# A change to a kernel

A Trainium2 kernel in Tile. Each change is traced through the code before it is run; then its result is given, and at the end why.

## The inputs

From the reference program:

~~~python
D_MODEL = 2048
BATCH = 1
SEQ = 1024
DEPTH = 1
GRID_W = 64
PLE_DIM = 256
D_ATTN = 1024
N_HEADS = 8
N_KV_HEADS = 2
HEAD_DIM = D_ATTN // N_HEADS
ROPE_THETA = 10000.0
Q_BLOCK = 128
D_SSM = 1024
SSM_GROUP = 16
N_SSM_GROUPS = D_SSM // SSM_GROUP
SSM_STATE = 64
DT_MIN = 0.001
DT_MAX = 0.1
D_MIX = D_ATTN + D_SSM
D_KV = N_KV_HEADS * HEAD_DIM
IN_SPLITS = (D_ATTN, D_KV, D_KV, D_ATTN, D_SSM, D_SSM)
D_IN = sum(IN_SPLITS)
EPS = 1e-6
kernel_name = "hybrid_gqa_axialrope_bis5_block"
~~~

The reference program's inputs, by name, type and shape:

~~~text
x: float32 [1, 1024, 2048]
p: float32 [1, 1, 1024, 256]
norm_mix: float32 [1, 2048]
w_in: float32 [1, 2048, 4608]
q_norm: float32 [1, 128]
k_norm: float32 [1, 128]
ssm_a_re: float32 [1, 2, 64, 64]
ssm_a_im: float32 [1, 2, 64, 64]
ssm_log_dt: float32 [1, 2, 64]
ssm_b_re: float32 [1, 2, 64, 64, 16]
ssm_b_im: float32 [1, 2, 64, 64, 16]
ssm_c_re: float32 [1, 2, 64, 16, 64]
ssm_c_im: float32 [1, 2, 64, 16, 64]
ssm_d: float32 [1, 1024]
w_glu: float32 [1, 1024, 2048]
b_glu: float32 [1, 2048]
w_out: float32 [1, 2048, 2048]
norm_ple: float32 [1, 2048]
w_ple_gate: float32 [1, 2048, 2048]
w_ple_proj: float32 [1, 256, 2048]
norm_final: float32 [2048]
~~~

## The kernel

This version passes the check below. Parts that the changes do not touch are left out, as marked.

~~~python
import math
from contextlib import ExitStack
import concourse.bass as bass
import concourse.tile as tile
from concourse import mybir
from concourse.masks import make_identity
from concourse._compat import with_exitstack
F32 = mybir.dt.float32
F32R = mybir.dt.float32r
I32 = mybir.dt.int32
ALU = mybir.AluOpType
AF = mybir.ActivationFunctionType
AX = mybir.AxisListType
SEQ = 1024
DM = 2048
KD = 16
# ... lines 17 to 20 left out
NG = 64
# ... lines 22 to 33 left out
class Lazy:
    def __init__(self, make):
        self.make, self.t = make, None
    def get(self):
        if self.t is None:
# ... lines 39 to 42 left out
def ssm_params(nc, pool, are, aim, ldt, sgn, prm_a, prm_b):
# ... lines 44 to 50 left out
    def tt(a, b, op, out=None, eng=nc.vector):
        out = new() if out is None else out
# ... lines 53 to 56 left out
    def ts(a, s1, op0, s2=None, op1=None, out=None):
        out = new() if out is None else out
        if s2 is None:
# ... lines 60 to 63 left out
    def stt(a, s, b, op0, op1, out=None):
        out = new() if out is None else out
# ... lines 66 to 69 left out
    def horner(x, coefs):
        acc = ts(x, coefs[-1], ALU.mult)
        for c in coefs[-2::-1]:
            acc = stt(acc, c, x, ALU.add, ALU.mult)
        return acc
# ... lines 75 to 98 left out
    def copy(out, a, eng=nc.vector):
        ops.append(lambda: eng.tensor_copy(g(out), g(a)))
    def power(re, im, k, rot):
        pl = nc.gpsimd
        n = 1 << k
        if k == 0:
            ops.append(lambda: pl.memset(prm_a[:, :, re], 1.0))
            ops.append(lambda: pl.memset(prm_a[:, :, im], 0.0))
            for c, r in ((re, 0), (im, 1)):
                copy(prm_a[:, :, c + 1], rot[:, r], pl)
            return
        sh = (128, NG, n)
        src = [prm_a[:, :, c : c + n] for c in (re, im)]
# ... lines 112 to 114 left out
        for o, x, op in ((0, 0, ALU.subtract), (1, 1, ALU.add)):
            tt(src[0], by[x], ALU.mult, t[0], pl)
            tt(src[1], by[1 - x], ALU.mult, t[1], pl)
# ... lines 118 to 132 left out
    half = ts(k, 0.5, ALU.mult)
    d = tt(half, rnd(half), ALU.subtract)
# ... lines 135 to 144 left out
    for _ in range(3):
        ph = cmul(ph, ph)
    rot = pair()
    copy(rot[:, 0], ph[:, 0])
    ts(ph[:, 1], sgn, ALU.mult, out=rot[:, 1])
    conj = pair()
    copy(conj[:, 0], ph[:, 0])
# ... lines 152 to 180 left out
    for n in range(T + 1):
        if n < T:
            for part, t in ((fw, T - 1 - n), (bw, n)):
                copy(cols(part, P_W + t, 8), e[part])
        if n > 0:
            c = cmul(e, conj)
            for part, t in ((fw, T - n), (bw, n - 1)):
                copy(cols(part, P_E + 8 + t, 8), c[part])
# ... lines 189 to 195 left out
class Kernel:
    NBIG = 33
    BUFS = {
        "W": 2, "tab": 1, "E": 1, "WT": 1, "r1": 1, "r2": 1, "vr": 1, "z": 1,
        "tz": 2, "tq": 2, "zz": 1, "t4": 1,
    }
    XRAW = ("tz", "tq", "zz", "t4")
# ... lines 203 to 205 left out
    def __init__(self, ctx, tc, ins, out):
        self.tc, self.nc, self.ctx = tc, tc.nc, ctx
        self.i, self.out = ins, out
        def pool(name, **kw):
            return ctx.enter_context(tc.tile_pool(name=name, **kw))
# ... lines 211 to 214 left out
        self.ps = pool("ps", bufs=1, space=bass.MemoryType.PSUM)
        self.dr = pool("dr", bufs=1, space=bass.MemoryType.DRAM)
        self.ncyc = 0
        self.bgs, self.fq, self.nt, self.paced = [], [], 0, False
    def bg(self, gen):
        self.bgs.append(gen)
    def tick(self):
# ... lines 222 to 227 left out
        if self.fq and self.fq[0][0] <= self.nt and (not self.paced or self.nt % 5 != 4):
# ... lines 229 to 232 left out
    def b4(self, name, shape=(128, SEQ), dt=F32):
        return self.big.tile(list(shape), dt, name=name, tag="big")
    def t2k(self, tag, shape=(128, 512), dt=F32):
        pool = self.sm if tag in self.XRAW else self.sp
        return pool.tile(list(shape), dt, name=tag, tag=tag, bufs=self.BUFS[tag])
    def cyc(self, tags=CYCLE):
        self.ncyc += 1
        return self.t2k(tags[(self.ncyc - 1) % len(tags)])
    def psA(self, name):
        return self.ps.tile([128, SEQ], F32, name=name, tag="A", bufs=2)
    def psC(self, name, shape=(128, 512)):
        return self.ps.tile(list(shape), F32, name=name, tag="C", bufs=4)
    @staticmethod
    def half(h):
        return slice(512 * h, 512 * h + 512)
    def split(self, H, L, src, scale=None):
        nc = self.nc
        if scale is None:
            nc.scalar.copy(H, src)
            nc.vector.tensor_tensor(L, src, H.bitcast(F32), ALU.subtract)
        else:
            nc.scalar.activation(H, src, AF.Copy, scale=scale)
            nc.vector.scalar_tensor_tensor(L, src, scale, H.bitcast(F32), ALU.mult, ALU.subtract)
    def split_pool(self, H, L, src):
        nc = self.nc
        nc.gpsimd.tensor_copy(H, src)
        nc.gpsimd.tensor_tensor(L, src, H.bitcast(F32), ALU.subtract)
    def rsqrt(self, ss, n, out, ev=None):
        nc = self.nc
        m = ss.shape[-1]
        w = self.t2k("tq", (128, 3, NH * T))
        v, r, t = w[:, 0, :m], w[:, 1, :m], w[:, 2, :m]
        if ev is None:
# ... lines 266 to 271 left out
        nc.vector.tensor_tensor(t, r, r, ALU.mult)
        nc.vector.tensor_tensor(t, t, v, ALU.mult)
        nc.vector.tensor_scalar(t, t, -0.5, 1.5, ALU.mult, ALU.add)
        nc.vector.tensor_tensor(out, r, t, ALU.mult)
    def colsum(self, sqs):
        pc = self.psC("cs")
        for i, sq in enumerate(sqs):
            for b in range(4):
                c, s = 4 * i + b, slice(128 * b, 128 * b + 128)
                self.nc.tensor.matmul(pc[:, c : c + 1], sq[:, s], self.ones[:, 0:1], start=True, stop=True)
        return pc[:, 0 : 4 * len(sqs)]
    def spread(self, cols):
        dg = self.t2k("tq", (128, 4, 128))
        for b in range(4):
            self.nc.vector.tensor_scalar(dg[:, b], self.ident, cols[:, b : b + 1], None, ALU.mult)
        return dg.rearrange("p b c -> p (b c)")
    def rows(self, dg):
        pc = self.psC("bc")
        self.nc.tensor.matmul(pc, self.ones, dg, start=True, stop=True)
        return pc
    def w_plan(self):
        q = []
        def tile_(w, nk):
            q.extend((w[:, 128 * j : 128 * min(j + 4, nk)], min(4, nk - j)) for j in range(0, nk, 4))
        w_in = self.i["w_in"]
        first = self.order[:2]
        for j in range(4):
            for kind, n in first:
                q.append((w_in[self.COL[kind] + n, :, self.half(j)], 4))
        for kind, n in self.order[2:]:
            tile_(w_in[self.COL[kind] + n], KD)
# ... lines 303 to 309 stand in the diff
        self.wi = 0
    def w_dma(self):
        src, k = self.wq[len(self.w_raw)]
        raw = self.wp.tile([128, 512], F32, name="wraw", tag="wraw", bufs=3)
        self.nc.sync.dma_start(raw[:, : k * 128], src)
        self.w_raw.append(raw)
    def w_split(self):
        n = len(self.w_hl)
        k = self.wq[n][1]
        H = self.wp.tile([128, 4, 128], F32R, name="wH", tag="wH", bufs=4)
        L = self.wp.tile([128, 4, 128], F32R, name="wL", tag="wL", bufs=4)
        self.split(H[:, :k], L[:, :k], self.w_raw[n].rearrange("p (k m) -> p k m", m=128)[:, :k])
        self.w_raw[n] = None
        self.w_hl.append((H, L))
    def w_next(self):
        n = self.wi
        while len(self.w_raw) < min(n + self.W_DMA + 1, self.w_end):
            while len(self.w_hl) < len(self.w_raw) - 2:
                self.w_split()
            self.w_dma()
        while len(self.w_hl) < min(n + self.W_SPLIT + 1, self.w_end):
            self.w_split()
        self.wi += 1
        r = self.w_hl[n]
        self.w_hl[n] = None
        return r
    def sw_plan(self):
        self.su = []
        for w, pairs, k0 in (
# ... lines 339 to 344 stand in the diff
        self.sr, self.shl, self.sg = {}, {}, 0
    def sw_dma(self, u, blocks):
        if u < len(self.su):
            for j in blocks:
                r = self.bk.tile([128, 512], F32, name="sraw", tag="sraw", bufs=6)
                self.nc.sync.dma_start(r, self.su[u][j])
                self.sr[u, j] = r
    def sw_sum(self, u, o, a, b, op):
        if o not in self.sr and isinstance(o[1], str):
            self.sr[o] = self.wp.tile([128, 512], F32, name="wraw", tag="wraw", bufs=3)
        eng = self.nc.vector if 18 <= u < 23 else self.nc.gpsimd
        eng.tensor_tensor(self.sr[o], self.sr[a], self.sr[b], op)
    def sw_prep(self, g):
        u, i = divmod(g, 7)
        if u >= len(self.su):
            return
        A11, A12, A21, A22, S1, S2 = ((u, j) for j in (0, 1, 2, 3, "s1", "s2"))
        src = (A11, A12, S2, A11, S1, A12, A22)[i]
        H = self.wp.tile([128, 4, 128], F32R, name="wH", tag="wH", bufs=4)
        L = self.wp.tile([128, 4, 128], F32R, name="wL", tag="wL", bufs=4)
        raw = self.sr[src].rearrange("p (k m) -> p k m", m=128)
        hp = self.ps.tile([128, 4, 128], F32, name="hp", tag="A", bufs=2)
        self.nc.scalar.copy(H, raw)
        self.nc.scalar.copy(hp, H.bitcast(F32))
        self.nc.vector.tensor_tensor(L, raw, hp, ALU.subtract)
        self.shl[g] = (H, L)
        if i == 0:
            self.sw_sum(u, S1, A21, A22, ALU.add)
            self.sw_sum(u, S2, S1, A11, ALU.subtract)
        elif i == 1:
            self.sw_sum(u, A11, A11, A21, ALU.subtract)
            del self.sr[A21]
        elif i == 2:
            self.sw_sum(u, A12, A12, S2, ALU.subtract)
            del self.sr[S2]
        elif i == 3:
            del self.sr[A11]
            self.sw_dma(u + 1, (0, 1))
        elif i == 4:
            del self.sr[S1]
        elif i == 5:
# ... lines 386 to 396 left out
    def consts(self):
# ... lines 398 to 401 left out
        self.g_ple = self.vec[:, 16:32]
        self.g_fin = self.vec[:, 32:48]
        self.b_glu = self.vec[:, 48:64]
        self.g_q = self.vec[:, 64:65]
        self.g_k = self.vec[:, 65:66]
        self.ident = c.tile([128, 128], F32, name="ident")
        make_identity(nc, self.ident)
        self.ones = c.tile([128, 128], F32, name="ones")
        nc.gpsimd.memset(self.ones, 1.0)
        self.dT = c.tile([64, NG], F32, name="dT")
        self.rope_t = c.tile([128, 2, 64], F32, name="rope_t")
        self.Bm = []
        for j in range(2):
            t = c.tile([128, 2, 2, 48], F32, name=f"Bm{j}")
            nc.gpsimd.memset(t, 0.0)
            self.Bm.append(t)
        self.rq = c.tile([128, NH * T], F32, name="rq")
        self.rqs = c.tile([128, NH * T], F32, name="rqs")
        self.rk = c.tile([128, T], F32, name="rk")
        self.ev = c.tile([128, T], F32, name="ev")
        self.xsq = c.tile([128, SEQ], F32, name="xsq")
    def scratch(self):
        def d(name, shape=(128, SEQ)):
            return self.dr.tile(list(shape), F32, name=name)
        self.d_u = [d(f"d_u{n}", (T, 128, C)) for n in range(8)]
        self.d_y = [d(f"d_y{n}", (T, 128, C)) for n in range(8)]
        self.d_ga = [d(f"d_ga{n}") for n in range(8)]
        self.d_gs = [d(f"d_gs{n}") for n in range(8)]
        self.d_q = [d(f"d_q{n}") for n in range(NH)]
        self.d_k = [d(f"d_k{n}") for n in range(NKV)]
        self.d_v = [d(f"d_v{n}") for n in range(NKV)]
        self.d_o = [d(f"d_o{n}") for n in range(NH)]
        self.d_y2 = [d(f"d_y2_{n}") for n in range(8)]
# ... lines 435 to 441 stand in the diff
        if k >= KD:
            return
        xt = self.xp.tile([128, SEQ], F32, name="xraw", tag="xraw", bufs=5)
        for s in [self.half(0), self.half(1)] if k == 0 else [slice(0, SEQ)]:
            self.nc.sync.dma_start(xt[:, s], self.i["xT"][k][:, s])
        self.xraw.append(xt)
    def x_split(self, k):
        H = self.b4(f"hH{k}", dt=F32R)
        L = self.b4(f"hL{k}", dt=F32R)
        self.hH.append(H)
        self.hL.append(L)
        for s in [self.half(0), self.half(1)] if k == 0 else [slice(0, SEQ)]:
            self.split(H[:, s], L[:, s], self.xraw[k][:, s], self.g_mix[:, k : k + 1])
    def x_sq(self, k):
        nc = self.nc
        xt = self.xraw[k]
        self.xraw[k] = None
        if k == 0:
            nc.scalar.activation(self.xsq, xt, AF.Square)
            return
        sq = self.xp.tile([128, SEQ], F32, name="xq", tag="xq", bufs=2)
        nc.scalar.activation(sq, xt, AF.Square)
        nc.vector.tensor_tensor(self.xsq, self.xsq, sq, ALU.add)
    def x_rstd(self):
        self.rstd = self.xsq
        pc = self.colsum([self.xsq[:, self.half(h)] for h in range(2)])
        yield
        self.rsqrt(pc, DM, self.rk)
        self.nc.vector.tensor_scalar(self.ev, pc, EPS / DM, EPS * EPS, ALU.mult, ALU.add)
        dg = [self.spread(self.rk[:, 4 * h : 4 * h + 4]) for h in range(2)]
        for _ in range(4):
            yield
        for h in range(2):
            r = self.rows(dg[h])
            self.nc.vector.tensor_copy(self.xsq[:, self.half(h)], r)
        yield
    def mm_k(self, ps, w, kk, k):
# ... lines 479 to 481 left out
        for h in range(2):
            s = self.half(h)
            nc.tensor.matmul(ps[h], H[:, kk, :], rH[:, s], start=(k == 0), stop=False)
            nc.tensor.matmul(ps[h], H[:, kk, :], rL[:, s], start=False, stop=False)
        for h in range(2):
            nc.tensor.matmul(ps[h], L[:, kk, :], rH[:, self.half(h)], start=False, stop=(k == KD - 1))
# ... lines 488 to 490 left out
    def inproj(self, kind, n, ps=None):
        ps = self.psA2(f"z{kind}{n}") if ps is None else ps
        for k in range(KD):
# ... lines 494 to 497 left out
        self.bg(getattr(self, "fin_" + kind)(n, ps))
    def evac(self, ps, h):
        z = self.t2k("tz")
        self.nc.vector.tensor_tensor(z, ps[h], self.rstd[:, self.half(h)], ALU.mult)
        return z, self.half(h)
# ... lines 503 to 520 left out
    def fin_v(self, j, ps):
        nc = self.nc
        zs = [self.evac(ps, h) for h in range(2)]
        for _ in range(8):
            yield
        os_ = []
        for z, s in zs:
# ... lines 528 to 530 left out
            o = self.t2k("tq")
            nc.scalar.copy(o, pc)
# ... lines 533 to 543 left out
    def rope(self, z, dst):
# ... lines 545 to 547 left out
        t2 = self.t2k("t4", (128, SEQ))
# ... lines 549 to 551 left out
        for _ in range(4):
            yield
        for h in range(2):
            s = self.half(h)
# ... lines 556 to 563 left out
    def evac_qk(self, ps, g):
        nc = self.nc
        z = self.t2k("zz", (128, SEQ))
        sq = [self.t2k("tq") for _ in range(2)]
        for h in range(2):
            nc.scalar.activation(z[:, self.half(h)], ps[h], AF.Copy, scale=g)
# ... lines 570 to 572 left out
    def fin_q(self, j, ps):
# ... lines 574 to 578 left out
        for _ in range(7):
# ... lines 580 to 590 left out
    def fin_k(self, j, ps):
        nc = self.nc
        z, sq = self.evac_qk(ps, self.g_k)
        for _ in range(7):
# ... lines 595 to 599 left out
        for _ in range(9):
            yield
        for h in range(2):
            s = self.half(h)
# ... lines 604 to 607 left out
    def params(self, pool):
        nc = self.nc
        src = {}
        for k in ("a_re", "a_im", "ldt"):
            src[k] = pool.tile([128, NG], F32, name=k)
            nc.sync.dma_start(src[k], self.i[k])
# ... lines 614 to 622 left out
        for n, op in enumerate(
            ssm_params(nc, pool, src["a_re"], src["a_im"], src["ldt"], sgn, prm_a, prm_b)
        ):
            if op == "table a":
                nc.sync.dma_start(self.d_pa, prm_a)
                for _ in range(12):
                    yield
            elif op == "table b":
# ... lines 631 to 645 left out
    def ssm_outer(self, dst, xr, xi, p1, p2):
        gp = self.nc.gpsimd
# ... lines 648 to 650 left out
        for out, x, pw in ((d, xr, p1), (tmp, xi, p2)):
            gp.tensor_tensor(out, x[:, :, None, :].to_broadcast(sh), pw[:, :, :, None].to_broadcast(sh), ALU.mult)
        gp.tensor_tensor(d, d, tmp, ALU.add)
    def ssm_E(self, b, pa, pb, bc):
        nc, gp, sm = self.nc, self.nc.gpsimd, self.sp
# ... lines 656 to 658 left out
        for out, x, c in ((bb, 0, P_C + 1), (bt, 1, P_C)):
            gp.tensor_tensor(
# ... lines 661 to 665 left out
        gp.tensor_tensor(bb, bb, bt, ALU.add)
        Bm = self.Bm[b % 2]
        src = bb.rearrange("p g r h -> p r g h")
        nc.scalar.copy(Bm[0:64, :, :, 0:16], src[0:64])
        nc.scalar.copy(Bm[64:128, :, :, 32:48], src[64:128])
        E = self.t2k("E", (128, 2, 2, 128))
        self.ssm_outer(E, bb[:, :, 0], bb[:, :, 1], pb[:, :, P_E + 8 : P_E + 24], pb[:, :, P_E : P_E + 16])
        return E
    def ssm_W(self, b, pa, pb, bc):
        sm, nc = self.sp, self.nc
        W = self.t2k("W", (128, 2, 2, 128))
        self.ssm_outer(W, bc[:, :, 2], bc[:, :, 3], pb[:, :, P_W : P_W + 16], pb[:, :, P_W + 8 : P_W + 24])
        tab = self.t2k("tab", (128, 2, 2, C))
# ... lines 679 to 686 left out
        for g in range(2):
            nc.scalar.activation(d0[:, g], self.ones, AF.Copy, scale=pa[:, g, P_RHO : P_RHO + 1])
        return W, tab, d0
    def ssm_WT(self, E):
# ... lines 691 to 695 left out
        WT = self.t2k("WT", (128, 2, 2, 128))
        nc.scalar.copy(WT, tr)
# ... lines 698 to 704 left out
    def ssm(self):
# ... lines 706 to 713 left out
        for _ in range(9):
            yield
        WT = self.ssm_WT(E)
        for _ in range(3):
# ... lines 718 to 723 left out
        for b in range(nb):
# ... lines 725 to 736 left out
            t1, t2, vr, z = (self.t2k(tag, sh) for tag in ("r1", "r2", "vr", "z"))
# ... lines 738 to 768 left out
            nc.scalar.copy(ks[0:16, :, 0 : T - 1, :], kp[0:16, :, 0 : T - 1, :])
            nc.scalar.copy(ks[32:48, :, 1:T, :], kp[32:48, :, 1:T, :])
# ... lines 771 to 774 left out
            u1, u2 = self.t2k("r1", sh), self.t2k("r2", sh)
            nc.vector.tensor_tensor(f4(u1), f4(z), cs, ALU.mult)
            nc.vector.tensor_tensor(f4(u2), f4(z), sn, ALU.mult)
            S = self.t2k("vr", sh)
            nc.vector.tensor_tensor(S[:, 0], u1[:, 0], u2[:, 1], ALU.subtract)
            nc.vector.tensor_tensor(S[:, 1], u1[:, 1], u2[:, 0], ALU.add)
# ... lines 781 to 787 left out
            for _ in range(2):
# ... lines 789 to 791 left out
            for g in range(2):
                src = kd[:, g, :]
                nc.sync.dma_start(M[:, g, :], bass.AP(kd.tensor, src.offset, [[16, T], [480, 16], [1, 128]]))
            for _ in range(2):
# ... lines 796 to 816 left out
            nc.scalar.copy(ys, Y)
# ... lines 818 to 824 left out
    def load_split(self, name, src, raw, pool=False):
        H, L = self.b4(name + "H", dt=F32R), self.b4(name + "L", dt=F32R)
        raw = self.t2k(raw, (128, SEQ))
        self.nc.sync.dma_start(raw, src)
        yield
        for h in range(2):
            yield
            s = self.half(h)
# ... lines 833 to 841 left out
    def attn_scores(self, b):
# ... lines 843 to 846 left out
        S = self.psA(f"S{h}_{t}")
        qs = slice(C * t, C * t + C)
        for n in range(2):
            s = self.half(n)
            nc.tensor.matmul(S[:, s], qH[:, qs], kH[:, s], start=True, stop=False)
            nc.tensor.matmul(S[:, s], qH[:, qs], kL[:, s], start=False, stop=False)
        for n in range(2):
            s = self.half(n)
# ... lines 855 to 862 left out
    def attn_exp(self, S, mx, col):
        P = self.b4(f"P{col}")
        self.nc.scalar.activation(
            P, S, AF.Exp, bias=mx[:, 1:2], scale=self.rqs[:, col : col + 1], accum_out=mx[:, 2:3]
        )
        return P, mx
    def attn_norm(self, P, mx):
        nc = self.nc
        nc.scalar.activation(P[:, 512:1024], P[:, 512:1024], AF.Copy, scale=mx[:, 3:4])
        nc.vector.tensor_scalar(P[:, 0:512], P[:, 0:512], mx[:, 3:4], None, ALU.mult)
    def attn_tr(self, P, PT, bi):
        nc = self.nc
        for hf in range(2):
            pc = self.psC("ptr", (128, 4, 128))
            for b in range(4):
                nc.tensor.transpose(pc[:, b], P[:, 512 * hf + 128 * b : 512 * hf + 128 * b + 128], self.ident)
            H, L = PT[hf]
            o = slice(128 * bi, 128 * bi + 128)
            nc.scalar.copy(H[:, :, o], pc)
            nc.vector.tensor_tensor(L[:, :, o], pc, H[:, :, o].bitcast(F32), ALU.subtract)
    def attn_pv(self, o, PT, h, hf):
        nc = self.nc
        vH, vL = self.att[f"v{h // REP}"]
        H, L = PT[hf]
        for k in range(4):
            kt = 4 * hf + k
            ks = slice(128 * kt, 128 * kt + 128)
            nc.tensor.matmul(o, vH[:, ks], H[:, k], start=(kt == 0), stop=False)
            nc.tensor.matmul(o, vH[:, ks], L[:, k], start=False, stop=False)
            nc.tensor.matmul(o, vL[:, ks], H[:, k], start=False, stop=(kt == 7))
# ... lines 893 to 906 left out
    def attention(self):
# ... lines 908 to 910 left out
        for b in range(NB + 4):
            if b < NB:
                h, t = b // T, b % T
                if t == 1 and h + 1 < NH:
                    self.bg(self.attn_next(h + 1))
# ... lines 916 to 923 left out
            if 0 <= c < NB:
                if c % 2 == 0:
                    PT[c // 2] = [
                        (self.b4("PTH", (128, 4, 256), F32R), self.b4("PTL", (128, 4, 256), F32R)) for _ in range(2)
# ... lines 928 to 939 left out
                self.attn_pv(self.o_ps, PT[c // 2], h, c % 2)
                if c % 2 == 1:
                    del PT[c // 2]
                    ga = self.att[f"ga{h}"]
                    s = slice(256 * pr, 256 * pr + 256)
                    nc.vector.tensor_tensor(ga[:, s], self.o_ps, ga[:, s], ALU.mult)
                    if pr == 3:
                        nc.sync.dma_start(self.d_o[h], ga)
            self.tick()
    def hl(self, name):
        return self.b4(name, (128, 2, 512), F32R)
    def put(self, X, key, src, gain=None, pool=False, wait=6):
        x = self.hl("st")
        self.nc.sync.dma_start(x[:, 1].bitcast(F32), src)
        self.fq.append((self.nt + wait, X, key, x, gain, pool))
    def fill(self, X, key, x, gain, pool):
        if pool:
            self.split_pool(x[:, 0], x[:, 1], x[:, 1].bitcast(F32))
        else:
            self.split(x[:, 0], x[:, 1], x[:, 1].bitcast(F32), gain)
        X[key] = (x[:, 0], x[:, 1])
    def y_prep(self, js, tiles):
        nc = self.nc
        for t, j in zip(tiles, js):
            nc.sync.dma_start(t.rearrange("p (t c) -> p t c", t=8), self.d_y[j].rearrange("t f c -> f t c"))
        for _ in range(5):
            yield
        for t in tiles:
            nc.scalar.activation(t, t, AF.Gelu_apprx_tanh)
        yield
        yield
# ... lines 971 to 977 stand in the diff
        for k in range(4):
            two = four()
            for i in range(2):
                for t, s_ in zip(two[i], src_parts(src[k + 4 * i], len(two[i]))):
# ... lines 982 to 987 stand in the diff
            gp.tensor_tensor(b[1], b[3], b[1], ALU.subtract)
            yield
            gp.tensor_tensor(b[3], b[3], b[0], ALU.subtract)
            yield
            gp.tensor_tensor(b[2], b[2], b[3], ALU.subtract)
            for _ in range(lag):
                yield
            for i in range(2):
                for t, d_ in zip(two[i], src_parts(self.d_t[s][k][i], len(two[i]))):
                    self.nc.sync.dma_start(d_, t)
    def four_cyc(self):
        return [[self.cyc(), self.cyc()] for _ in range(2)]
    def four_sm(self):
        return [[self.t2k(tag, (128, SEQ))] for tag in ("zz", "t4")]
    def put_product(self, X, i, s, src, share=False, **kw):
        for k in range(4):
            a = {
                0: src[k][:, 0:512],
                1: src[k + 4][:, 0:512],
                2: self.d_t[s][k][1][:, 512:1024],
                3: self.d_t[s][k][0][:, 512:1024],
                4: self.d_t[s][k][0][:, 0:512],
                5: src[k + 4][:, 512:1024],
                6: self.d_t[s][k][1][:, 0:512],
# ... lines 1012 to 1017 stand in the diff
        for i in range(7):
            H, L = self.sw_next()
            ps = self.psC("pr")
            for k in range(4):
                while (i, k) not in X:
                    assert self.fq
                    self.tick()
                x = X[i, k]
                nc.tensor.matmul(ps, H[:, k], x[0], start=(k == 0), stop=False)
                nc.tensor.matmul(ps, H[:, k], x[1], start=False, stop=False)
                nc.tensor.matmul(ps, L[:, k], x[0], start=False, stop=(k == 3))
                self.tick()
            thread.send(ps)
            if i == 3 and nxt is not None:
                next(nxt)
            hook(i)
    def later(self, n, *dmas):
        for _ in range(n):
            yield
        for dst, src in dmas:
            self.nc.sync.dma_start(dst, src)
    def u_glu(self, n):
        nc = self.nc
        h0, h1 = self.half(0), self.half(1)
        bv, bg = self.b_glu[:, n : n + 1], self.b_glu[:, n + 8 : n + 9]
        def v(x):
            return x.rearrange("p (t c) -> p t c", t=4)
        def rev(x):
            return v(x)[:, ::-1, :]
        gs = self.bk.tile([128, SEQ], F32, name="cx", tag="cx", bufs=4)
        nc.sync.dma_start(gs, self.d_gs[n])
        ps = yield
        u1 = self.t2k("tz")
        nc.scalar.copy(u1, ps)
        ps = yield
        v0 = self.t2k("tq")
        nc.vector.scalar_tensor_tensor(v0, ps, bv, u1, ALU.add, ALU.add)
        nc.gpsimd.tensor_tensor(v(v0), v(v0), rev(gs[:, h0]), ALU.mult)
        ps = yield
        nc.vector.tensor_tensor(u1, ps, u1, ALU.add)
        ps = yield
        u2 = self.t2k("tz")
        nc.vector.tensor_tensor(u2, ps, u1, ALU.add)
        ps = yield
        g1 = self.t2k("tq")
        nc.vector.tensor_tensor(g1, ps, u2, ALU.add)
        nc.vector.scalar_tensor_tensor(u1, ps, bv, u1, ALU.add, ALU.add)
        def half_1():
            yield
            nc.scalar.activation(g1, g1, AF.Sigmoid, bias=bg)
            yield
            nc.gpsimd.tensor_tensor(v(g1), v(g1), rev(gs[:, h1]), ALU.mult)
            for _ in range(5):
                yield
            nc.vector.tensor_tensor(v(gs[:, h1]), rev(u1), rev(g1), ALU.mult)
        def half_0():
            yield
            nc.scalar.activation(u2, u2, AF.Sigmoid, bias=bg)
            yield
            yield
            nc.vector.tensor_tensor(v(gs[:, h0]), rev(v0), rev(u2), ALU.mult)
            for _ in range(5):
                yield
            nc.sync.dma_start(self.d_ms[n], gs)
        self.bg(half_1())
        ps = yield
        nc.vector.tensor_tensor(u1, ps, u1, ALU.add)
        ps = yield
        nc.vector.tensor_tensor(u2, ps, u2, ALU.add)
        self.bg(half_0())
        yield
    def u_out(self, m, src, dst, sq):
        nc = self.nc
        h0, h1 = self.half(0), self.half(1)
        r = []
        for j in range(2):
            t = self.bk.tile([128, SEQ], F32, name="cx", tag="cx", bufs=4)
            nc.sync.dma_start(t, src[2 * m + j])
# ... lines 1096 to 1098 left out
        def done(x, h, ps):
            self.bg(close(x, h, ps))
        def close(x, h, ps):
            for _ in range(3):
# ... lines 1103 to 1105 left out
                return
            yield
            yield
            acc = self.xsq[:, h]
            if m == 0 and x is r[0 if h is h0 else 1]:
                nc.scalar.activation(acc, x[:, h], AF.Square)
            else:
                s2 = self.t2k("tq")
                nc.scalar.activation(s2, x[:, h], AF.Square)
                yield
                nc.gpsimd.tensor_tensor(acc, acc, s2, ALU.add)
        ps = yield
        u1 = self.t2k("tz")
        nc.scalar.copy(u1, ps)
        add(r[0], h0, u1)
        ps = yield
        done(r[0], h0, ps)
        ps = yield
        nc.vector.tensor_tensor(u1, ps, u1, ALU.add)
        ps = yield
        u2 = self.t2k("tz")
        nc.vector.tensor_tensor(u2, ps, u1, ALU.add)
        add(r[1], h1, u2)
        add(r[1], h0, u2)
        ps = yield
        nc.vector.tensor_tensor(u1, ps, u1, ALU.add)
        add(r[0], h1, u1)
        done(r[1], h1, ps)
        ps = yield
        done(r[0], h1, ps)
        self.bg(self.later(8, (dst[2 * m], r[0])))
        ps = yield
# ... lines 1138 to 1144 stand in the diff
                H, L = self.w_next()
            while k not in xs:
                assert self.bgs or self.fq
                self.tick()
            x = xs[k]
            nc.tensor.matmul(ps, H[:, k % 4], x[0], start=(k == 0), stop=False)
            nc.tensor.matmul(ps, H[:, k % 4], x[1], start=False, stop=False)
# ... lines 1152 to 1174 stand in the diff
            nc.scalar.activation(self.rk[:, 0:1], self.ones[:, 0:1], AF.Sqrt)
        nc.vector.tensor_tensor(t, pp, t, ALU.mult)
        eng = nc.vector if last else nc.gpsimd
        eng.tensor_tensor(hp, ho, t, ALU.add)
        if last:
            self.last_sq = self.t2k("tq")
            nc.scalar.activation(self.last_sq, hp, AF.Square)
            return
        yield
        if n == 0:
            nc.scalar.activation(acc, hp, AF.Square)
        else:
            s2 = self.t2k("tq")
            nc.scalar.activation(s2, hp, AF.Square)
            nc.gpsimd.tensor_tensor(acc, acc, s2, ALU.add)
        if hf == 1 and n % 3 == 2:
            nc.scalar.activation(hp, hp, AF.Copy, scale=self.g_fin[:, n : n + 1])
    def finish(self, hf, hs, acc):
        nc = self.nc
        if hf == 0:
            for _ in range(5):
                yield
        pc = self.colsum([acc])
        if hf == 1:
            part = self.t2k("tq", (128, 4))
            nc.vector.tensor_scalar(part, pc, 1.0, None, ALU.mult)
            pc = self.colsum([self.last_sq])
            nc.vector.tensor_tensor(part, pc, part, ALU.add)
            pc = part
        yield
        yield
        self.rsqrt(pc, DM, self.rk[:, 0:4])
        dg = self.spread(self.rk[:, 0:4])
        for _ in range(5):
            yield
        r = self.rows(dg)
        nc.scalar.copy(acc, r)
        for n in range(16):
            g = self.g_fin[:, n : n + 1]
            if hf == 1 and n % 3 == 2:
                nc.gpsimd.tensor_tensor(hs[n], hs[n], acc, ALU.mult)
            else:
                nc.vector.scalar_tensor_tensor(hs[n], hs[n], g, r if hf == 1 else acc, ALU.mult, ALU.mult)
            if hf == 0:
                self.bg(self.later(4, (self.out[n][:, self.half(hf)], hs[n])))
                yield
                yield
                continue
            eng = nc.scalar if n % 2 else nc.sync
            eng.dma_start(self.out[n][:, self.half(hf)], hs[n])
    def p_load(self, hf, pT):
        raw = []
        for k in range(2):
            t = self.bk.tile([128, 512], F32, name="cx", tag="cx", bufs=4)
            self.nc.sync.dma_start(t, self.i["pT"][k][:, self.half(hf)])
            raw.append(t)
        yield
        yield
        for k in range(2):
            H, L = (self.bk.tile([128, 512], F32R, name="sraw", tag="sraw", bufs=6) for _ in range(2))
            self.split(H, L, raw[k])
            pT[k] = (H, L)
# ... lines 1237 to 1268 stand in the diff
        xT = [self.i["xT"][n] for n in range(KD)]
        stages = [
# ... lines 1271 to 1280 stand in the diff
            def hook(i):
                if n == 0 and i == 0:
# ... lines 1283 to 1320 stand in the diff
        [("k", 0), ("k", 1), ("v", 0), ("v", 1)] + [("q", j) for j in range(NH)],
        [("ga", j) for j in range(8)] + [("gs", j) for j in range(4)],
    ):
        order += [_a, _b]
    order += [("gs", j) for j in range(4, 8)]
    def run(self):
        self.hH, self.hL, self.xraw, self.att = [], [], [], {}
        self.consts()
        self.scratch()
        self.w_plan()
        self.sw_plan()
        first = [self.psA2("zf0"), self.psA2("zf1")]
        xpool = self.tc.tile_pool(name="xp", bufs=1)
        self.xp = xpool.__enter__()
        self.w_dma()
        self.x_dma(0)
        self.w_dma()
        self.x_dma(1)
        self.x_dma(2)
        self.x_dma(3)
        self.w_split()
        self.x_split(0)
        self.w_split()
        self.x_split(1)
        self.x_sq(0)
        for k in range(KD):
            if k % 4 == 0:
                w = [self.w_next(), self.w_next()]
            for n in range(2):
                self.mm_k(first[n], w[n], k % 4, k)
            self.x_dma(k + 4)
            if k + 2 < KD:
                self.x_split(k + 2)
            if k + 1 < KD:
# ... lines 1355 to 1362 left out
        for k in range(KD):
# ... lines 1364 to 1366 left out
            if k == 10:
                self.bg(params)
            if k == 1:
                self.bg(self.x_rstd())
            if k == 8:
                for n in range(2):
                    self.bg(getattr(self, "fin_" + self.order[n][0])(self.order[n][1], first[n]))
            self.tick()
        self.bg(getattr(self, "fin_" + kind)(j, third))
        for i, (kind, j) in enumerate(self.order[3:]):
            if i == 5:
# ... lines 1378 to 1382 left out
                self.bg(self.ssm_gen)
            if i == len(self.order) - 4:
                assert self.ssm_gen not in self.bgs
                self.bg(self.attn_first())
                self.bg(self.y_prep((6, 7), [self.b4("y6"), self.b4("y7")]))
            elif i >= len(self.order) - 7:
                m = 2 * (i - len(self.order) + 7)
                self.bg(self.y_prep((m, m + 1), [self.t2k("zz", (128, SEQ)), self.t2k("t4", (128, SEQ))]))
            self.inproj(kind, j)
        self.drain()
        X = {}
        NB = NH * T
        for b in self.attention():
            if b == 3:
                tm = self.t_make(0, self.d_y2, self.four_cyc, 4, 4)
                self.bg(tm)
            elif b == NB - 6:
                assert tm not in self.bgs
                ssm_pool.__exit__(None, None, None)
                self.bk = self.ctx.enter_context(self.tc.tile_pool(name="bk", bufs=1))
                self.put_product(X, 0, 0, self.d_y2, pool=True, wait=2)
                self.sw_dma(0, range(4))
            elif b == NB - 4 or b == NB - 2:
                self.put_product(X, (b - NB + 6) // 2, 0, self.d_y2, pool=True, wait=2)
            elif b == NB:
                self.put_product(X, 3, 0, self.d_y2, wait=2)
            elif b == NB + 1:
                self.put_product(X, 4, 0, self.d_y2, wait=2)
            elif b == NB + 2:
                self.sw_prep(0)
            elif b == NB + 3:
                self.sw_prep(1)
        self.put_product(X, 5, 0, self.d_y2, wait=6)
# ... lines 1416 to 1421 left out
def layout(inputs):
    import numpy as np
    a = {k: np.asarray(v) for k, v in inputs.items()}
    def tok(m):
        d = m.shape[-1]
        return m.reshape(C, T, d).transpose(2, 1, 0).reshape(d // 128, 128, SEQ)
# ... lines 1428 to 1436 left out
    r["pT"] = tok(a["p"][0, 0])
# ... lines 1438 to 1440 left out
    r["w_gate"] = w(a["w_ple_gate"][0])
# ... lines 1442 to 1471 left out
def unlayout(o):
    import numpy as np
    return np.ascontiguousarray(o.reshape(DM, T, C).transpose(2, 1, 0).reshape(1, SEQ, DM))
_INS = ["xT", "pT", "w_in", "w_glu", "w_out", "w_gate", "w_proj", "vec", "dT", "a_re", "a_im", "ldt", "bc", "rope"]
def kernel(**inputs):
# ... lines 1477 to 1489 left out
    out = nc.dram_tensor("out_0_dram", (KD, 128, SEQ), _mybir.dt.float32, kind="ExternalOutput").ap()
# ... lines 1491 to 1494 left out
~~~

## The check

Each version is built for the chip and then run in the instruction-level simulator with its race detector on. The run must end, and the outputs must be finite and agree with the reference within bounds. A version can fail by a data race, a semaphore race, a deadlock, NaN or inf, wrong values, a read of memory that it has not written, or a refusal by the build. The simulator fills memory that was never written with NaN and refuses most reads of bytes that still belong to an earlier tile. Tile gives a tile its slot at its first write; tiles of one tag take their slots in the order in which the code first writes them, while other ready work may be reordered; a deadlock over slots is found when the kernel is built. The race detector takes semaphore waits and drains, with what follows from them, as order. Queue order serves between TensorE's matmuls and transposes, except in the row-tile case below; on another engine it does not order a compute instruction's write after an earlier compute instruction's read, whatever the distance. It also counts as data races, when nothing orders them, two engines on one PSUM bank and 32-partition quadrant, reads included; two matmuls from different row tiles of one tiling mode into one bank and quadrant; and two Pool instructions in which different Q7 cores both read or both write the same 16 partitions, the cores being counted from each operand's start partition. A wait on an engine's compute instruction covers its earlier compute instructions. Most reads of SBUF or PSUM bytes last written under another tensor's name are refused, padding included.

## Change 1, to the kernel above

~~~diff
--- before.py
+++ after.py
@@ -303,7 +303,7 @@
         self.w_end = len(q)
         for _ in range(2):
             for n in range(16):
-                tile_(self.i["w_gate"][n], 16)
+                tile_(self.i["w_gate"][n][:, 1024:], 8)
                 tile_(self.i["w_proj"][n], 2)
         self.wq = q
         self.w_raw, self.w_hl = [], []
@@ -339,6 +339,7 @@
             (self.i["w_glu"], [(n, n + 8) for n in range(8)], 0),
             (self.i["w_out"], [(2 * m, 2 * m + 1) for m in range(8)], 0),
             (self.i["w_out"], [(2 * m, 2 * m + 1) for m in range(8)], 8),
+            (self.i["w_gate"], [(2 * m, 2 * m + 1) for m in range(8)], 0),
         ):
             for pr in pairs:
                 self.su.append([w[n][:, 128 * k : 128 * k + 512] for n in pr for k in (k0, k0 + 4)])
@@ -435,7 +436,8 @@
         self.d_ms = [d(f"d_ms{n}") for n in range(8)]
         self.d_p = [d(f"d_p{n}") for n in range(KD)]
         self.d_h = [d(f"d_h{n}") for n in range(KD)]
-        self.d_t = [[d(f"d_t{s}_{k}", (2, 128, SEQ)) for k in range(4)] for s in range(3)]
+        self.d_t = [[d(f"d_t{s}_{k}", (2, 128, SEQ)) for k in range(4)] for s in range(4)]
+        self.d_g = [d(f"d_g{n}") for n in range(KD)]
         self.d_pa = d("d_pa", (128, NG, NPA))
         self.d_pb = d("d_pb", (128, NG, NPB))
     def x_dma(self, k):
@@ -971,7 +973,7 @@
         for t, j in zip(tiles, js):
             nc.sync.dma_start(self.d_y2[j][:, 0:512], t[:, 512:1024])
             nc.sync.dma_start(self.d_y2[j][:, 512:1024], t[:, 0:512])
-    def t_make(self, s, src, four, k_wait, lag):
+    def t_make(self, s, src, four, k_wait, lag, gain=None):
         gp = self.nc.gpsimd
         def src_parts(a, n):
             return [a] if n == 1 else [a[:, self.half(0)], a[:, self.half(1)]]
@@ -982,6 +984,12 @@
                     self.nc.sync.dma_start(t, s_)
             b = [x for p in two for t in p for x in ([t] if len(p) == 2 else [t[:, self.half(0)], t[:, self.half(1)]])]
             for _ in range(k_wait):
+                yield
+            if gain is not None:
+                for i in range(2):
+                    kt = k + 4 * i
+                    self.nc.scalar.activation(two[i][0], two[i][0], AF.Copy, scale=gain[:, kt : kt + 1])
+                yield
                 yield
             gp.tensor_tensor(b[0], b[1], b[0], ALU.subtract)
             yield
@@ -1012,6 +1020,9 @@
             }[i]
             if share:
                 kw["pool"] = (4 * i + k) % 7 == 6
+            if s == 3 and i in (0, 1, 5):
+                kt = k + 4 * (i > 0)
+                kw["gain"] = self.g_ple[:, kt : kt + 1]
             self.put(X, (i, k), a, **kw)
     def unit(self, X, thread, nxt, hook):
         nc = self.nc
@@ -1138,7 +1149,31 @@
         done(r[1], h0, ps)
         self.bg(self.later(8, (dst[2 * m + 1], r[1])))
         yield
-    def mm_half(self, ps, nk, xs, each=None):
+    def u_gate(self, m):
+        nc = self.nc
+        h0, h1 = self.half(0), self.half(1)
+        r = [self.bk.tile([128, SEQ], F32, name="cx", tag="cx", bufs=4) for _ in range(2)]
+        ps = yield
+        u1 = self.t2k("tz")
+        nc.scalar.copy(u1, ps)
+        ps = yield
+        nc.vector.tensor_tensor(r[0][:, h0], ps, u1, ALU.add)
+        ps = yield
+        nc.vector.tensor_tensor(u1, ps, u1, ALU.add)
+        ps = yield
+        u2 = self.t2k("tz")
+        nc.vector.tensor_tensor(u2, ps, u1, ALU.add)
+        ps = yield
+        nc.vector.tensor_tensor(u1, ps, u1, ALU.add)
+        nc.vector.tensor_tensor(r[1][:, h1], ps, u2, ALU.add)
+        ps = yield
+        nc.vector.tensor_tensor(r[0][:, h1], ps, u1, ALU.add)
+        self.bg(self.later(8, (self.d_g[2 * m], r[0])))
+        ps = yield
+        nc.vector.tensor_tensor(r[1][:, h0], ps, u2, ALU.add)
+        self.bg(self.later(8, (self.d_g[2 * m + 1], r[1])))
+        yield
+    def mm_half(self, ps, nk, xs):
         nc = self.nc
         for k in range(nk):
             if k % 4 == 0:
@@ -1152,23 +1187,22 @@
             nc.tensor.matmul(ps, L[:, k % 4], x[0], start=False, stop=(k == nk - 1))
             if k % 2:
                 self.tick()
-                if each:
-                    each(k)
     def h_rstd(self):
-        for _ in range(3):
+        for _ in range(8):
             yield
         pc = self.colsum([self.xsq[:, self.half(h)] for h in range(2)])
         yield
         self.rsqrt(pc, DM, self.rk[:, 0:8])
         dg = [self.spread(self.rk[:, 4 * h : 4 * h + 4]) for h in range(2)]
-        for _ in range(4):
+        for _ in range(10):
             yield
         for h in range(2):
             self.nc.scalar.copy(self.xsq[:, self.half(h)], self.rows(dg[h]))
-    def fin_g(self, hf, n, pg, pp, ho, hp, acc):
+    def fin_g(self, hf, n, pg, pp, ho, gp, hp, acc):
         nc = self.nc
         t = self.t2k("tz")
-        nc.vector.tensor_tensor(t, pg, self.xsq[:, self.half(hf)], ALU.mult)
+        nc.vector.tensor_tensor(t, pg, gp, ALU.add)
+        nc.vector.tensor_tensor(t, t, self.xsq[:, self.half(hf)], ALU.mult)
         nc.scalar.activation(t, t, AF.Sigmoid)
         last = hf == 1 and n == 15
         if last:
@@ -1237,32 +1271,34 @@
             yield
     def put_h(self, hg, hf, ks, wait=4):
         for k in ks:
-            self.put(hg, k, self.d_h[k][:, self.half(hf)], self.g_ple[:, k : k + 1], wait=wait)
-    def gate(self, hf, hg, nhg):
+            self.put(hg, k - 8, self.d_h[k][:, self.half(hf)], self.g_ple[:, k : k + 1], wait=wait)
+    def gate(self, hf, hg, pT, nxt):
         nc = self.nc
         sl = self.half(hf)
-        hs, pT = [], {}
+        hs = []
         acc = self.t2k(("zz", "t4")[hf])
-        self.bg(self.p_load(hf, pT))
+        def load(n):
+            x = self.bk.tile([128, 2, 512], F32, name="cx", tag="cx", bufs=4)
+            nc.sync.dma_start(x[:, 0], self.d_h[n][:, sl])
+            nc.sync.dma_start(x[:, 1], self.d_g[n][:, sl])
+            return x
+        x = load(0)
         for n in range(16):
             if n % 2 == 0:
                 hp = self.b4(f"h{hf}_{n}", (128, 2, 512))
             pg = self.psC("pg")
-            ho = self.bk.tile([128, 512], F32, name="cx", tag="cx", bufs=4)
-            nc.sync.dma_start(ho, self.d_h[n][:, sl])
-            if hf == 0 and n == 0:
-                self.bg(self.h_rstd())
-            if hf == 0 and 12 <= n < 15:
-                self.put_h(nhg, 1, range(3 * n - 36, 3 * n - 33))
-            if hf == 0 and n == 15:
-                self.mm_half(pg, 16, hg, lambda k: k < 15 and self.put_h(nhg, 1, [9 + k // 2], wait=3))
-            else:
-                self.mm_half(pg, 16, hg)
+            if hf == 0 and n == 13:
+                self.put_h(nxt[0], 1, range(8, 16))
+            y = load(n + 1) if n < 15 else None
+            self.mm_half(pg, 8, hg)
             pp = self.psC("pp")
             self.mm_half(pp, 2, pT)
             hs.append(hp[:, n % 2])
-            self.bg(self.fin_g(hf, n, pg, pp, ho, hs[n], acc))
-        if hf == 1:
+            self.bg(self.fin_g(hf, n, pg, pp, x[:, 0], x[:, 1], hs[n], acc))
+            x = y
+        if hf == 0:
+            self.bg(self.p_load(1, nxt[1]))
+        else:
             self.drain()
         self.bg(self.finish(hf, hs, acc))
     def back(self, X):
@@ -1271,10 +1307,11 @@
             (self.d_y2, self.u_glu),
             (self.d_o, lambda m: self.u_out(m, xT, self.d_p, False)),
             (self.d_ms, lambda m: self.u_out(m, self.d_p, self.d_h, True)),
+            (self.d_h, self.u_gate),
         ]
-        hg = {}
+        hg, pT = {}, {}
         self.paced = True
-        units = [(s, u, stages[s][1](u)) for s in range(3) for u in range(8)]
+        units = [(s, u, stages[s][1](u)) for s in range(4) for u in range(8)]
         next(units[0][2])
         nX = {}
         for n, (s, u, thread) in enumerate(units):
@@ -1283,38 +1320,40 @@
                     self.put_product(X, 6, 0, self.d_y2)
                 if u < 7:
                     if u == 6 and i == 6:
-                        if s < 2:
+                        if s < 3:
                             self.put_product(nX, 0, s + 1, stages[s + 1][0])
                         else:
                             self.w_end = len(self.wq)
                             self.w_dma()
-                            self.put_h(hg, 0, range(5))
-                elif s < 2:
+                            self.put_h(hg, 0, range(8, 13))
+                elif s < 3:
                     if i < 6:
-                        self.put_product(nX, i + 1, s + 1, stages[s + 1][0], wait=8, share=True)
+                        self.put_product(nX, i + 1, s + 1, stages[s + 1][0], wait=8)
                 else:
-                    if i < 2:
-                        if i == 1:
-                            self.w_dma()
-                            self.w_dma()
-                        self.put_h(hg, 0, range(5 + 4 * i, 9 + 4 * i), wait=8)
-                    elif i == 2:
-                        self.put_h(hg, 0, [13], wait=8)
+                    if i == 0:
+                        self.put_h(hg, 0, range(13, 16), wait=8)
+                    elif i == 1:
+                        self.w_dma()
+                        self.w_dma()
                     elif i == 5:
                         for _ in range(2):
                             self.w_split()
+                        self.bg(self.p_load(0, pT))
             if u == 1 and s < 2:
                 self.bg(self.t_make(s + 1, stages[s + 1][0], self.four_sm, 14, 8))
+            elif u == 3 and s == 2:
+                self.bg(self.t_make(3, self.d_h, self.four_sm, 12, 6, self.g_ple))
+            elif u == 1 and s == 3:
+                self.bg(self.h_rstd())
             self.unit(X, thread, units[n + 1][2] if n + 1 < len(units) else None, hook)
             if u == 7:
                 X, nX = nX, {}
-        self.paced = False
         while self.bgs:
             self.tick()
-        self.put_h(hg, 0, [14, 15], wait=3)
-        nhg = {}
-        self.gate(0, hg, nhg)
-        self.gate(1, nhg, None)
+        self.paced = False
+        nxt = ({}, {})
+        self.gate(0, hg, pT, nxt)
+        self.gate(1, *nxt, None)
     COL = {"q": 0, "k": 8, "v": 10, "ga": 12, "u": 20, "gs": 28}
     order = [("u", j) for j in range(8)]
     for _a, _b in zip(
~~~

### Trace

1. The hunks in order.
 - `w_plan`: `w_gate` entries become columns 1024 onward, 8 k-tiles.
 - `sw_plan`: eight more units, pairs (2m, 2m+1) of `w_gate`, k0 = 0.
 - `scratch`: `d_t` grows to four sets; `d_g` is new, 16 DRAM tiles.
 - `t_make`: new `gain`, two ScalarE scalings in place and two more yields.
 - `put_product`: for s == 3 and i in 0, 1, 5 a `gain` from `g_ple`.
 - `u_gate`: new thread, tags cx, tz, PSUM "pr", writes `d_g`.
 - `mm_half`, `h_rstd`, `fin_g`: `each` is removed, waits are longer, `gp` is added before the multiply by `xsq`.
 - `put_h`, `gate`: keys k - 8, 8 k-tiles, `load` of `d_h` and `d_g` into one cx tile, `p_load` moved.
 - `back`: fourth stage with source `d_h`, 32 units, `t_make(3, self.d_h, ...)` at s == 2, u == 3, `h_rstd` at s == 3, u == 1.

2. Does the weight stream still match its consumers? Per n, `tile_(…[:, 1024:], 8)` gives two entries of 4, and `w_proj` gives one of 2. `mm_half(pg, 8, hg)` calls `w_next` at k = 0 and 4, `mm_half(pp, 2, pT)` once. That is three and three. The slice of 1024 columns covers `128 * j : 128 * min(j + 4, 8)` for j = 0, 4. The stream matches.

3. Do the keys match? `put_h` stores under k - 8 for k = 8..15. For hf = 0 the ranges are 8..12 and 13..15, eight keys 0..7. For hf = 1 all eight are put at n == 13. The gain column stays `k`, the true feature tile. Complete.

4. Is the gain right in the product? Entries 0, 1, 5 read raw `src[k]`, `src[k + 4]`, `src[k + 4]`; kt = k for i = 0 and k + 4 for i = 1, 5. Entries 2, 3, 4, 6 read `d_t[3]`, already scaled in `t_make`. With `four_sm` each `two[i]` holds one [128, 1024] tile, so `two[i][0]` covers both halves. `kw["gain"]` is overwritten on each such k and `kw` is local to each call; the `share=True` that would make `fill` drop the gain on Pool is gone from the stage calls. No scaling is lost.

5. Does `u_gate` combine the products as `u_out` does? In `u_out`: r0h0 = p1 + p2; u1 = p1 + p3; u2 = p4 + u1; r1h1 = p5 + u2; u1 += p5; r0h1 = p6 + u1; r1h0 = p7 + u2. `u_gate` has the same seven lines. Each VectorE add takes one PSUM input (`ps`) and one SBUF input, which the Trainium skill's PSUM page requires. Both tz tiles are finished before the next unit writes its own.

6. Who writes `d_h` before the new early reader? The call is `elif u == 3 and s == 2: self.bg(self.t_make(3, self.d_h, self.four_sm, 12, 6, self.g_ple))`, placed before `self.unit(...)` of u == 3. The generator has no yield ahead of its first DMAs: `for k in range(4): two = four()`, then for i = 0, 1 a DMA from `src[k + 4 * i]`. Its first advance therefore reads `d_h[0]` and `d_h[4]`.

7. When is `d_h[4]` written? It belongs to m = 2, `dst[2 * m]`, in `self.bg(self.later(8, (dst[2 * m], r[0])))`. Counting yields in `u_out`, that line runs after the sixth send, i = 5. A unit ticks four times per i, so it runs after tick 24 of unit 2. `later` yields eight times, then issues the DMA on its ninth advance: tick 33 counted from unit 2's start. Unit 2 has 28 ticks, so the write is issued at tick 5 of unit 3.

8. Can extra ticks in unit 2 close this gap? They come only from `while (i, k) not in X`. X for stage 2 was put during stage 1's units 6 and 7 and is all consumed by unit 0, so units 1 and 2 find every key. `hook` does nothing at s == 2, u == 2. There are no extra ticks.

9. How does `tick` advance the generators? Lines 222 to 227 are left out. The numbers used elsewhere (`later(8, …)`, waits matched to units, a list `bgs` with membership asserts) fit one advance of every generator per tick. Under that reading `t_make` reads `d_h[4]` on tick 1 of unit 3 and the write comes on tick 5. A head-first queue would not fit, since long generators such as `ssm_gen` run beside `fin_*`.

10. Do the later trips have the same fault? One trip has 12 + 2 + 1 + 1 + 6 = 22 yields. k = 1 reads `d_h[5]` at tick 23; that write comes at tick 9. k = 2 reads `d_h[6]` at tick 45, written at tick 33 of unit 3. k = 3 reads `d_h[7]` at tick 67, written at tick 37. Only the first trip is early, by four ticks.

11. Did the older calls have this hazard? At u == 1 of s = 0 the source is `d_o`, finished by attention; at u == 1 of s = 1 it is `d_ms`, whose last store is issued by `half_0` within roughly ten ticks of unit 7's end of stage 0. Both sources were complete. The new call is the first to read a source that its own stage is still producing.

12. What does the early read give? Dependencies follow the order in which the code traces instructions, so a read traced before the tile's first write gets no wait on it. `d_h[4]` is a DRAM tile with no other writer, and its bytes hold the simulator's NaN or have no slot. This is an unwritten read, before any NaN could reach `d_t`, `d_g` or the output.

13. Remaining places. `d_g[2m]` stores run `later(8)` after the units; the loop `while self.bgs: self.tick()` before `gate` flushes them, so `load(0)` finds its tiles written. `h_rstd` starts at u == 1 of stage 3, 28 ticks after the last `close`, so `xsq` is complete. `p_load(1)` takes sraw slots after all matmuls of half 0 on the old `pT` are traced. No further fault appears.

14. Weighing: the early read of `d_h[4]` is fixed by program order on every schedule, subject only to the unseen body of `tick`. The forecast is failure by reading memory that was never written; NaN in the output is the second candidate if the read itself is let through.

Verdict before the run: it reads memory that it has not written, or goes out of bounds (chance of passing: 12 in 100).

### Result

The version produced NaN or inf.

~~~text
NonfiniteError: d_h4_182 has 131072 nan elements, 100%
~~~

## Trying a fix

Steps 6, 7 and 10 found this fault. The message's `d_h4_182` is `d_h[4]`; its 131072 NaN elements, 100%, are all 128 × 1024, so nothing had been written. The first `t_make(3, ...)` trip must start after that store, yet finish before stage 3's products read `d_t[3]`.

~~~diff
--- before.py
+++ after.py
@@ -1319,4 +1319,6 @@
                 if n == 0 and i == 0:
                     self.put_product(X, 6, 0, self.d_y2)
+                if s == 2 and u == 3 and i == 3:
+                    self.bg(self.t_make(3, self.d_h, self.four_sm, 12, 6, self.g_ple))
                 if u < 7:
                     if u == 6 and i == 6:
@@ -1342,6 +1344,4 @@
             if u == 1 and s < 2:
                 self.bg(self.t_make(s + 1, stages[s + 1][0], self.four_sm, 14, 8))
-            elif u == 3 and s == 2:
-                self.bg(self.t_make(3, self.d_h, self.four_sm, 12, 6, self.g_ple))
             elif u == 1 and s == 3:
                 self.bg(self.h_rstd())
~~~

With one advance per tick, which is likely, `d_h[4]` is stored at tick 5 of unit 3 and now read at tick 17; the later trips move equally. The 88 yields put the last `d_t[3]` store at tick 21 of unit 6, before product 2 is put after tick 8 of unit 7. Twelve and 15 ticks of slack remain. No tile is added. A slot or race fault in the new gate, hidden so far, is the main risk. Chance of passing: 79 in 100.

The patched version passed the check.

The run confirms that the later start cures the fault on the simulator; the patched version was not run on a chip. The forecast's "The 88 yields" is false: four trips of 23 make 92, so the last store comes at tick 25 of unit 6, with 11 ticks of slack, not 15. The start moves back 16 ticks, and the order still hangs on tick counts that rest on the left-out body of `tick`.

## Why change 1 failed

The deciding rule comes from the order in which the code is traced, with the check's NaN fill showing the breach: a load traced before its tile's only write has no earlier write to wait for. Before the change, each `t_make` call read a source whose stores were already traced. A chip would be harmed (not run): the load would take whatever DRAM held. The Trainium skill's page on DMA asks a dependent DMA to wait on the earlier one's semaphore.

The trace in hindsight. The cause was right, but the kind of failure was not: step 14 forecast "reading memory that was never written" as a refusal and put NaN second, while the checker reported NaN. Steps 6, 7 and 9 decided it.

Step 10 is false: "12 + 2 + 1 + 1 + 6 = 22 yields". Three yields separate the four subtractions, so a trip has 12 + 2 + 3 + 6 = 23. Trips k = 1, 2, 3 read at ticks 24, 47 and 70, not 23, 45 and 67. Its conclusion that only the first trip is early stands.

Step 9 rested on the left-out body of `tick`; the result and the pass of the patched version agree with its reading. Step 12 left open NaN bytes or "no slot"; the result settles it as NaN.

To carry over. When a background generator reads DRAM tiles that the same stage still stores through delayed generators, count the ticks to each tile's store and to its first load, since a load traced before the store gets no wait on it.
